# A change to a kernel

A Trainium2 kernel in Tile. Each change is traced through the code before it is run; then its result is given, and at the end why.

## The inputs

From the reference program:

~~~python
D_MODEL = 1024
BATCH = 1
SEQ = 512
DEPTH = 2
GRID_W = 64
CTX_LEN = 256
N_HEADS = 16
HEAD_DIM = D_MODEL // N_HEADS
NA_ROWS = 8
NA_COLS = 16
CONV_WIDTH = 3
FFN_HIDDEN = -(-8 * D_MODEL // (3 * 256)) * 256
EPS = 1e-6
NEG_INF = -1e30
kernel_name = "hybrid_conv_natten_prefix_dit"
_drawn_inputs = setup_inputs
def setup_inputs(seed: int = 0) -> dict:
    key = jax.random.key(seed)
    ks = jax.random.split(key, 18)
    D = D_MODEL
    n_conv = (DEPTH + 1) // 2
    n_attn = DEPTH // 2
    def nrm(k, shape):
        return jax.random.normal(k, shape, jnp.float32)
    def lin(k, shape, fan_in, gain=1.0):
        return nrm(k, shape) * (gain * fan_in ** -0.5)
    def norm_gain(k, shape):
        return 1.0 + 0.05 * nrm(k, shape)
    return {
        "x": nrm(ks[0], (BATCH, SEQ, D)),
        "c": nrm(ks[1], (BATCH, D)),
        "ctx": nrm(ks[2], (BATCH, CTX_LEN, D)),
        "c_ctx": nrm(ks[3], (D,)),
        "w_ada": lin(ks[4], (DEPTH, D, 6 * D), D, 0.5),
        "b_ada": 0.02 * nrm(ks[5], (DEPTH, 6 * D)),
        "norm_mix": norm_gain(ks[6], (DEPTH, D)),
        "norm_ffn": norm_gain(ks[7], (DEPTH, D)),
        "conv_w_in": lin(ks[8], (n_conv, D, 3 * D), D),
        "conv_w": lin(ks[9], (n_conv, CONV_WIDTH, D), CONV_WIDTH),
        "conv_w_out": lin(ks[10], (n_conv, D, D), D),
        "attn_w_qkv": lin(ks[11], (n_attn, D, 3 * D), D),
        "attn_q_norm": norm_gain(ks[12], (n_attn, HEAD_DIM)),
        "attn_k_norm": norm_gain(ks[13], (n_attn, HEAD_DIM)),
        "attn_rpb": 0.02 * nrm(ks[14], (n_attn, N_HEADS, 2 * NA_ROWS - 1, 2 * NA_COLS - 1)),
        "attn_w_out": lin(ks[15], (n_attn, D, D), D),
        "ffn_w_in": lin(ks[16], (DEPTH, D, 2 * FFN_HIDDEN), D),
        "ffn_w_out": lin(ks[17], (DEPTH, FFN_HIDDEN, D), FFN_HIDDEN),
    }
def setup_inputs(seed=0):
    import zlib
    import numpy as np
    out = dict(_drawn_inputs(seed))
    spreads = {}
    factors = {'ctx': 2.89, 'norm_ffn': 2.809, 'attn_q_norm': 8.0, 'attn_k_norm': 8.0, 'attn_rpb': 200.0}
    for name, (base, spread) in spreads.items():
        noise = np.random.default_rng([zlib.crc32(name.encode()), seed]).standard_normal(out[name].shape)
        drawn = base * np.exp(spread * noise) if base else spread * noise
        out[name] = __import__('jax').numpy.asarray(drawn.astype(out[name].dtype))
    for name, factor in factors.items():
        out[name] = (out[name] * factor).astype(out[name].dtype)
    return out
~~~

## The kernel

This version passes the check below. Parts that the changes do not touch are left out, as marked.

~~~python
from contextlib import ExitStack, nullcontext
import numpy as np
import concourse.bass as bass
import concourse.tile as tile
from concourse import mybir
from concourse._compat import with_exitstack
F32 = mybir.dt.float32
F32R = mybir.dt.float32r
AF = mybir.ActivationFunctionType
ALU = mybir.AluOpType
AX = mybir.AxisListType
P = 128
D = 1024
KT = D // P
NX = 512
NC = 256
NH = 16
HD = 64
HID = 2816
HT = HID // P
EPS = 1e-6
BIG = 1e30
V_BADA, V_NMIX, V_NFFN, V_CONV, V_C, V_CC, V_QN, V_KN = 0, 96, 112, 128, 152, 160, 168, 169
V_N = 170
C_ID, C_IND, C_SEL, C_MASK = 0, 128, 160, 288
MASK_AT = {0: (0, 192), 1: (192, 256), 2: (192, 256), 3: (448, 192)}
C_N = C_MASK + 640
# ... lines 28 to 44 left out
):
    nc = tc.nc
    const = ctx.enter_context(tc.tile_pool(name="const", bufs=1))
    xr = ctx.enter_context(tc.tile_pool(name="xr", bufs=1))
    hx = ctx.enter_context(tc.tile_pool(name="hx", bufs=1))
    wp = ctx.enter_context(tc.tile_pool(name="wp", bufs=3))
    nrm = ctx.enter_context(tc.tile_pool(name="nrm", bufs=2))
    psum = ctx.enter_context(tc.tile_pool(name="psum", bufs=1, space=bass.MemoryType.PSUM))
    rings, turn = {}, {}
    def deal(**uses):
        rings.clear()
        rings.update(uses)
    def bank(use, name):
        ring = rings[use]
        turn[use] = turn.get(use, -1) + 1
        return psum.tile([P, 512], F32, name=name, tag=f"b{ring[turn[use] % len(ring)]}")
    vt = const.tile([P, V_N], F32, name="vt")
    nc.sync.dma_start(out=vt, in_=vec)
    ct = const.tile([P, C_N], F32, name="ct")
# ... lines 64 to 66 left out
    sel = const.tile([P, P], F32R, name="sel")
    nc.vector.tensor_copy(out=sel, in_=ct[:, C_SEL:C_SEL + P])
    ones = const.tile([P, 32], F32, name="ones")
    nc.vector.memset(ones, 1.0)
    ones2 = const.tile([P, 2, 32], F32, name="ones2")
# ... lines 72 to 74 left out
    eps = const.tile([P, 1], F32, name="eps")
    nc.vector.memset(eps, EPS)
    pick = const.tile([P, 4, P], F32, name="pick")
# ... lines 78 to 80 left out
    cs = const.tile([P, KT, 32], F32, name="cs")
# ... lines 82 to 84 left out
    mod = [const.tile([P, 2, 48], F32, name=f"mod{i}") for i in range(2)]
    gains = {(0, 0): const.tile([P, 2, KT], F32, name="gain00")}
    x_t = [xr.tile([P, NX], F32, name=f"x{f}") for f in range(KT)]
    cc = [xr.tile([P, NX], F32, name=f"c{f}", tag=f"o{f}") for f in range(KT // 2)]
    c_t = [cc[f % 4][:, f // 4 * NC:(f // 4 + 1) * NC] for f in range(KT)]
    class Group:
        def __init__(self, key, tiles, cond, c0, n):
            self.key, self.cond, self.c0, self.n = key, cond, c0, n
            self.tiles = [t[:, c0:c0 + n] for t in tiles]
        def of(self, operand):
            return [[t[:, self.c0:self.c0 + self.n] for t in part] for part in operand]
    X, C = Group("x", x_t, 0, 0, NX), Group("c", c_t, 1, 0, NC)
    XA, XB = Group("x", x_t, 0, 0, NX // 2), Group("x", x_t, 0, NX // 2, NX // 2)
    FULL = {"x": X, "c": C}
    def in_order(inst):
        return tc.keep_in_program_order(inst)
    def load_set():
        return tc.keep_in_program_order(nc.scalar.add_instruction(mybir.InstLoadActFuncSet(
            name=nc.get_next_instruction_name(), engine=mybir.EngineType.Activation, act_func_set_id=6)))
    def behind(inst, prev):
        tc.add_manual_dep(inst, prev.name, mybir.DependencyInfo(
            mybir.DependencyClass.NoSync, mybir.DependencyReason.DATA), reason="order")
    def split(hi, lo, src, after=None, ordered=False):
        pinned = in_order if ordered else lambda m: m
        a = pinned(nc.scalar.copy(out=hi, in_=src))
        b = pinned(nc.vector.tensor_tensor(out=lo, in0=src, in1=hi.bitcast(F32), op=ALU.subtract))
        if after is not None:
            behind(a.ins, after[0])
            behind(b.ins, after[1])
    hold = {}
    class Stream:
        def __init__(self, items, ahead=1):
            self.items, self.ahead, self.i, self.done, self.blocks = items, ahead, 0, [], {}
            self.hold = dict(hold)
            hold.clear()
        def _emit(self):
            key, half, src, nk, wide = self.items[len(self.done)]
            if key not in self.blocks:
                raw = wp.tile([P, 2048], F32, name="raw", tag="raw")
# ... lines 124 to 128 left out
            wh = wp.tile([P, 8 * P], F32R, name="wh", tag="wh")
            wl = wp.tile([P, 8 * P], F32R, name="wl", tag="wl")
# ... lines 131 to 133 left out
            self.done.append([(wh_v[:, k, :], wl_v[:, k, :]) for k in range(nk)])
        def next(self):
            while len(self.done) < min(len(self.items), self.i + 1 + self.ahead):
                self._emit()
            w = self.done[self.i]
            self.done[self.i] = None
            self.i += 1
            return w
    def block(key, w, r0, nk, c0):
        src = w[r0:r0 + nk * P, c0:c0 + 256].rearrange("(k p) c -> p k c", p=P)
        return [(key, half, src, nk, 256) for half in range(2)]
    def single(key, w, r0, nk, c0):
        return [(key, 0, w[r0:r0 + nk * P, c0:c0 + P].rearrange("(k p) c -> p k c", p=P), nk, P)]
    def mm3_steps(outs, ws, hi, lo, step=0, first=True, last=True):
        nk = len(hi)
        for k in range(nk):
# ... lines 150 to 161 left out
    mm3_steps.begun, mm3_steps.pin, mm3_steps.pin_all = [], False, False
    def mm3(outs, ws, hi, lo, hooks=None, first=True, last=True):
        mm3_steps.begun = []
        for k in mm3_steps(outs, ws, hi, lo, 1 if hooks else 0, first, last):
            if hooks and k in hooks:
                hooks[k]()
                mm3_steps.pin = True
    class Ada:
        def __init__(self, pool):
            self.pool = pool
            self.steps = [(i, q, half) for i in range(2) for q in range(4 if i == 0 else 0, 12) for half in range(2)]
            self.pos, self.todo = 0, None
        def first_load(self, k0, n, part):
            nk = 8 // n
            raw = wp.tile([P, 2048], F32, name="raw", tag="raw")
            raw = raw.rearrange("p (k w c) -> p k w c", k=nk, w=2)
            for w in range(2):
                c0 = w * D + k0 * P
                in_order(nc.sync.dma_start(
                    out=raw[:, :, w, :], in_=w_ada[0, part * nk * P:(part + 1) * nk * P, c0:c0 + n * P].rearrange(
                        "(k p) c -> p k c", p=P)))
            return raw
        def first_sum(self, n, part, raw, between=None):
            nk, wd = 8 // n, n // 2 * P
            if part == 0:
                self.ps = bank("ada", "ada_ps")
            for j in range(4):
                for k in range(part * nk, part * nk + nk):
                    kk = k - part * nk
                    if between is not None and j == 2 and kk == 0:
                        between()
                    in_order(nc.tensor.matmul(
                        self.ps[32 * j:32 * j + 32, :wd], cs[:, k, :], raw[:, kk, j // 2, j % 2 * wd:(j % 2 + 1) * wd],
                        start=(k == 0), stop=(k == KT - 1)))
        def first_finish(self, k0, n):
            wd = n // 2 * P
            row = nrm.tile([P, 512], F32, name="row", tag="row", bufs=1)
# ... lines 199 to 204 left out
            def cols(v):
                return v.rearrange("p (w k) -> p w k", w=2)[:, :, k0:k0 + n].rearrange("p w (j s) -> p w j s", j=2)
# ... lines 207 to 212 left out
        def step(self, n=1):
            for _ in range(n):
                if self.pos < len(self.steps):
                    self._step(*self.steps[self.pos])
                    self.pos += 1
        def _step(self, i, q, half):
            raw = wp.tile([P, 2048], F32, name="raw", tag="raw")
# ... lines 220 to 223 left out
            if half == 0:
                self.flush()
                self.acc = [self.pool.tile([P, 512], F32, name=f"aa{c}", tag=f"aa{c}", bufs=1) for c in range(1 + both)]
            for kk in range(4):
                k = half * 4 + kk
                for c in range(1 + both):
# ... lines 230 to 239 left out
                    else:
                        pr = nrm.tile([P, 512], F32, name="pr", tag="t")
# ... lines 242 to 259 left out
        def finish(self, i, g):
            row = nrm.tile([P, 512], F32, name="row", tag="row", bufs=1)
# ... lines 262 to 276 left out
            gt = const.tile([P, 2, KT], F32, name=f"gain{i}{which}")
# ... lines 278 to 282 left out
    def modv(i, cond, which, f):
        return mod[i][:, cond, which * 8 + f:which * 8 + f + 1]
    def newton(v, y):
        nc.vector.tensor_tensor(out=v, in0=v, in1=y, op=ALU.mult)
        nc.vector.scalar_tensor_tensor(out=v, in0=v, scalar=-0.5, in1=y, op0=ALU.mult, op1=ALU.mult)
        return nc.vector.scalar_tensor_tensor(out=y, in0=v, scalar=1.5, in1=y, op0=ALU.add, op1=ALU.mult)
    def rsqrt(v, y):
        nc.scalar.activation(out=y, in_=v, func=AF.Ln)
        nc.scalar.activation(out=y, in_=y, func=AF.Exp, scale=-0.5)
        newton(v, y)
    def operand(key):
        n = FULL[key].n
        return [[hx.tile([P, n], F32R, name=f"h{key}{part}{f}", tag=f"h{key}{part}{f}") for f in range(KT)]
                for part in "hl"]
    class Norm:
        def __init__(self, grp, i, which, slot, apart=1):
            self.grp, self.i, self.which, self.slot, self.apart, self.parts = grp, i, which, slot, apart, []
            self.a = nrm.tile([P, grp.n], F32, name=f"acc{slot}", tag=f"acc{slot}", bufs=1)
            self.bc, self.done = None, {}
        def square(self, f, eng):
# ... lines 303 to 309 left out
            sq = nrm.tile([P, NX], F32, name="sq", tag="sq")[:, :n]
# ... lines 311 to 318 left out
        def stats(self, use="mm", ordered=True, urgent=False):
            ch = self.grp.n // 4
            v = nrm.tile([P, P], F32, name="v", tag="v", bufs=1)[:, :ch]
            self.y = nrm.tile([P, P], F32, name="y", tag="y", bufs=1)[:, :ch]
            with tc.high_priority() if urgent else nullcontext():
                st = bank(use, "st")
                for p, part in enumerate([self.a] + self.parts):
                    for j in range(4):
                        m = nc.tensor.matmul(st[32 * j:32 * j + 32, 0:ch], ones, part[:, j * ch:(j + 1) * ch],
                                             start=(p == 0), stop=(p == self.apart))
                        if ordered:
                            tc.keep_in_program_order(m)
                nc.vector.tensor_scalar(out=v, in0=st[:, 0:ch], scalar1=1.0 / D, scalar2=EPS,
                                        op0=ALU.mult, op1=ALU.add)
                nc.scalar.activation(out=self.y, in_=st[:, 0:ch], func=AF.Ln, scale=1.0 / D, bias=eps)
                e = nc.scalar.activation(out=self.y, in_=self.y, func=AF.Exp, scale=-0.5)
                self.ready = (e.ins, newton(v, self.y).ins)
        def spread(self, use="mm", ordered=True):
            ch = self.grp.n // 4
            self.bc = bank(use, "bc")
            for j in range(4):
                m = nc.tensor.matmul(self.bc[:, j * ch:(j + 1) * ch], pick[:, j, :], self.y, start=True, stop=True)
                if ordered:
                    tc.keep_in_program_order(m)
        def apply(self, out, use="mm", ordered=True, urgent=False, tiles=range(KT)):
            grp, i, which = self.grp, self.i, self.which
            n, cond = grp.n, grp.cond
            his, los = grp.of(out)
            with tc.high_priority() if urgent else nullcontext():
                if self.bc is None:
                    self.spread(use, ordered)
                bc = self.bc
                for f in tiles:
                    t = nrm.tile([P, NX], F32, name="t", tag="t")[:, :n]
                    sh = modv(i, cond, 3 * which, f)
                    nc.vector.scalar_tensor_tensor(out=t, in0=grp.tiles[f], scalar=gains[(i, which)][:, cond, f:f + 1],
                                                   in1=bc[:, :n], op0=ALU.mult, op1=ALU.mult)
                    a = nc.scalar.activation(out=his[f], in_=t, func=AF.Identity, bias=sh)
                    b = nc.vector.scalar_tensor_tensor(out=los[f], in0=t, scalar=sh, in1=his[f].bitcast(F32),
                                                       op0=ALU.add, op1=ALU.subtract)
                    self.done[f] = (a.ins, b.ins)
    def residual_tile(i, gate, f, grp, w, src, norm, hooks=None):
        hi, lo = grp.of(src)
        ps = bank("mm", "ps")[:, :grp.n]
        mm3([ps], [w], hi, lo, hooks)
        residual_add(i, gate, f, grp, ps, norm)
    def residual_add(i, gate, f, grp, ps, norm):
        nc.vector.scalar_tensor_tensor(out=grp.tiles[f], in0=ps, scalar=modv(i, grp.cond, gate, f),
                                       in1=grp.tiles[f], op0=ALU.mult, op1=ALU.add)
        if norm is not None:
            norm.square(f, nc.gpsimd)
    def residual(stream, i, gate, groups, srcs, norms=None, out=None, use="ada"):
        tail = 2 if len(groups) == 2 and norms else 0
        ws = {}
        for f in range(KT):
            ws[f] = stream.next()
            for g, grp in enumerate(groups):
                if g == 0 or f < KT - tail:
                    residual_tile(i, gate, f, grp, ws[f], srcs[g], norms and norms[g])
        if not tail:
            return
        mm3_steps.pin_all = True
        for f, hooks in ((KT - 2, {5: lambda: norms[0].stats(use, urgent=True)}), (KT - 1, {3: lambda: norms[0].spread(use)})):
            residual_tile(i, gate, f, groups[1], ws[f], srcs[1], norms[1], hooks)
        mm3_steps.pin_all = False
        norms[0].apply(out, use, urgent=True)
        hold.update({1: norms[0].ready, 2: norms[0].done[3]})
    def swiglu(tmp, ap_, i, groups, hs, chunks, ada=None, begin=None, norms=None, out=None, end=None):
        w_in, w_out = ffn_w_in[i], ffn_w_out[i]
        items, t0 = [], 0
        for ci, n_t in enumerate(chunks):
            for pr in range(n_t // 2):
                c = (t0 + 2 * pr) * P
                g = block(((ci, pr), "g"), w_in, 0, KT, c)
                u = block(((ci, pr), "u"), w_in, 0, KT, HID + c)
                items += [g[0], u[0], g[1], u[1]]
            for fp in range(KT // 2):
# ... lines 396 to 398 left out
        def gate(g, pg, pu, srcs):
            n = groups[g].n
            sg = tmp.tile([P, NX], F32, name="sg", tag="ta")[:, :n]
            nc.scalar.activation(out=sg, in_=pg[:, :n], func=AF.Silu)
            nc.vector.tensor_tensor(out=sg, in0=pu[:, :n], in1=sg, op=ALU.mult)
            ah = ap_.tile([P, n], F32R, name=f"ah{g}", tag=f"ah{g}")
            al = ap_.tile([P, n], F32R, name=f"al{g}", tag=f"al{g}")
            split(ah, al, sg)
            srcs[g][0].append(ah)
            srcs[g][1].append(al)
        for ci, n_t in enumerate(chunks):
            srcs = [([], []) for _ in groups]
            tt = 0
            if ci == 0 and begin is not None:
                ws = [st.next() for _ in range(2)]
                pss, prev = {}, {}
                def in_turn(g):
                    for m in mm3_steps.begun if g in prev else ():
                        behind(m, prev[g])
                    prev[g] = mm3_steps.last
                for g, sub, hooks, hooks3 in begin:
                    c0, c1 = sub.c0, sub.c0 + sub.n
                    if g not in pss:
                        pss[g] = [bank("mm", "ps") for _ in range(3)]
                    mm3_steps.pin_all = c0 == 0 and g == 0
                    mm3([p[:, c0:c1] for p in pss[g][:2]], ws[:2], *sub.of(hs[g]), hooks)
                    mm3_steps.pin_all = False
                    in_turn(g)
                    if c1 == groups[g].n:
                        gate(g, pss[g][0], pss[g][1], srcs)
                    if c0 == 0:
                        if len(ws) < 3:
                            ws.append(st.next())
                        grp = groups[g]
                        if grp.n == sub.n:
                            mm3([pss[g][2][:, :grp.n]], [ws[2]], *grp.of(hs[g]), hooks3)
                if begin[0][1].n < groups[0].n:
                    mm3([pss[0][2]], [ws[2]], *groups[0].of(hs[0]))
                if ada is not None:
                    ada.flush()
                wu = st.next()
                for g, grp in enumerate(groups):
                    pu = bank("mm", "ps")
                    mm3([pu[:, :grp.n]], [wu], *grp.of(hs[g]))
                    gate(g, pss[g][2], pu, srcs)
                tt = 2
                if ada is not None:
                    ada.step(2)
            while tt < n_t:
                wg, wu = st.next(), st.next()
                for g, grp in enumerate(groups):
                    pg, pu = bank("mm", "ps"), bank("mm", "ps")
                    hi, lo = grp.of(hs[g])
                    mm3([pg[:, :grp.n]], [wg], hi, lo)
                    if ada is not None and g == 0 and tt > 2:
                        ada.flush()
                    mm3([pu[:, :grp.n]], [wu], hi, lo)
# ... lines 456 to 458 left out
                tt += 1
            last = ci == len(chunks) - 1
            if last and end is not None:
                norms, out = end()
            residual(st, i, 5, groups, srcs, norms if last else None, out)
    deal(mm=list(range(6)), aux=[6], ada=[7])
    with ExitStack() as l0:
        tmp = l0.enter_context(tc.tile_pool(name="tmp0", bufs=2))
        ap0 = l0.enter_context(tc.tile_pool(name="ap0", bufs=8))
        ada = Ada(tmp)
        load_set()
        nX, nC = Norm(X, 0, 0, 0), Norm(C, 0, 0, 1)
        w_in = conv_w_in[0]
        items = []
        for pr in range(1, KT // 2):
            c, u, b = [block((pr, part), w_in, 0, KT, part * D + pr * 256) for part in (1, 2, 0)]
            items += [c[0], u[0], b[0], c[1], u[1], b[1]]
        for pr in range(KT // 2):
            items += block((("o", pr), ""), conv_w_out[0], 0, KT, pr * 256)
        st = Stream(items)
        hs = [operand("x"), operand("c")]
        groups = [X, C]
        srcs = [([], []), ([], [])]
        def conv(g, grp, f, pc, pu, pb):
            n, pad = grp.n, 8 if g == 0 else 1
            cg = tmp.tile([P, NX], F32, name="cg", tag="ta")[:, :n]
            nc.scalar.copy(out=cg, in_=pc)
            z = tmp.tile([P, NX + 16], F32, name="z", tag="tb")[:, :n + 2 * pad]
            nc.vector.tensor_tensor(out=z[:, pad:pad + n], in0=pu, in1=cg, op=ALU.mult)
            nc.gpsimd.memset(z[:, 0:1], 0.0)
            nc.gpsimd.memset(z[:, n + 2 * pad - 1:n + 2 * pad], 0.0)
            if g == 0:
                nc.gpsimd.tensor_copy(out=z[:, 1:8], in_=z[:, pad + n - 8:pad + n - 1])
                nc.gpsimd.tensor_copy(out=z[:, pad + n:pad + n + 7], in_=z[:, pad + 1:pad + 8])
            wv = [vt[:, V_CONV + j * KT + f:V_CONV + j * KT + f + 1] for j in range(3)]
            a = tmp.tile([P, NX], F32, name="a", tag="ta")[:, :n]
# ... lines 495 to 499 left out
            ah = ap0.tile([P, n], F32R, name=f"ah{g}", tag=f"ah{g}")
            al = ap0.tile([P, n], F32R, name=f"al{g}", tag=f"al{g}")
            split(ah, al, a)
            srcs[g][0].append(ah)
            srcs[g][1].append(al)
        def first_weights(q, j):
            part = (1, 2, 0)[j]
            if q < 2:
                raw = wp.tile([P, 8 * P], F32, name="fraw", tag="wh" if q == 0 else "wl")
            elif j == 2:
                raw = tmp.tile([P, 512], F32, name="fraw", tag=f"aa{q - 2}", bufs=1)
            elif q == 2:
                raw = tmp.tile([P, NX], F32, name="fraw", tag="ta")
            else:
                raw = tmp.tile([P, NX + 16], F32, name="fraw", tag="tb")
# ... lines 515 to 518 left out
            if q < 2:
                wh, wl = (ap0.tile([P, NX], F32R, name=nm, tag=nm) for nm in ("ah0", "al0"))
            else:
                if q == 2:
                    late[j] = [wp.tile([P, 8 * P], F32R, name=nm, tag=nm) for nm in ("wh", "wl")]
# ... lines 524 to 539 left out
        mm3_steps.pin_all = True
# ... lines 541 to 564 left out
            def products(j, hooks=None):
                w = [half[k0:k0 + 2] for half in ws[j]]
                mm3(pss[j], w, *[part[k0:k0 + 2] for part in hs[0]], hooks, q == 0, q == 3)
# ... lines 568 to 577 left out
        mm3_steps.pin_all = False
        nC.apply(hs[1], urgent=True)
# ... lines 580 to 588 left out
        for f in range(2, KT):
            pss = [[bank("mm", "ps")[:, :grp.n] for _ in range(3)] for grp in groups]
            for j in range(3):
                w = st.next()
                for g, grp in enumerate(groups):
                    mm3([pss[g][j]], [w], *grp.of(hs[g]))
                if j == 0:
                    ada.flush()
            for g, grp in enumerate(groups):
                conv(g, grp, f, *pss[g])
            ada.step(4 if f == 3 else 2)
        ada.flush()
        norms, hs = [Norm(X, 0, 1, 0), Norm(C, 0, 1, 1)], [operand("x"), operand("c")]
        residual(st, 0, 2, groups, srcs, norms, hs[0])
        norms1, hs1 = [], [operand("x"), operand("c")]
        def end():
            ada.flush()
            load_set()
            norms1.extend([Norm(X, 1, 0, 0), Norm(C, 1, 0, 1)])
            return norms1, hs1[0]
        nC = norms[1]
        swiglu(tmp, ap0, 0, groups, hs, (6, 8, 8), ada,
               [(0, X, {4: nC.stats}, {1: lambda: nC.apply(hs[1])}), (1, C, None, None)], end=end)
    deal(mm=[0, 1, 2], s=[3, 4], tp=[5, 6], op=[7])
    NK = NC + NX + 64
    with ExitStack() as l1:
        pa = l1.enter_context(tc.tile_pool(name="pa", bufs=2))
        po = l1.enter_context(tc.tile_pool(name="po", bufs=1))
# ... lines 617 to 619 left out
        sqc = nrm.tile([P, NX], F32, name="sqc", tag="acc0", bufs=1)
        nc.gpsimd.memset(sqc, 0.0)
        w = attn_w_qkv[0]
        items = []
        for pr in range(KT // 2):
            q, k, v = [block((pr, part), w, 0, KT, part * D + pr * 256) for part in range(3)]
            items += [q[0], k[0], v[0], q[1], k[1], v[1]]
        for pr in range(KT // 2):
            items += block((("o", pr), ""), attn_w_out[0], 0, KT - 2, pr * 256)
        st = Stream(items)
        def project(pr, r):
            wq, wk, wv = st.next(), st.next(), st.next() if pr else None
            q_sb = pa.tile([P, NX], F32, name="q_sb", tag="q_sb", bufs=1)
            k_sb = pa.tile([P, NC + NX], F32, name="k_sb", tag="k_sb", bufs=1)
            v_sb = pa.tile([P, NC + NX], F32, name="v_sb", tag="v_sb", bufs=1)
            r.update(q_sb=q_sb, k_sb=k_sb, v_sb=v_sb)
            bias = pa.tile([P, 2, 256], F32, name="bias", tag="bias", bufs=1)
            nc.scalar.dma_start(out=bias, in_=rpb[2 * pr:2 * pr + 2].rearrange("h q k -> q h k"))
            def take(ps, n, dst, gain, sq):
                if sq is None:
                    nc.scalar.copy(out=dst, in_=ps[:, :n])
                    return
                nc.scalar.activation(out=sq[:, :n], in_=ps[:, :n], func=AF.Square)
                nc.scalar.activation(out=dst, in_=ps[:, :n], func=AF.Copy, scale=gain)
            sq_q = nrm.tile([P, NX], F32, name="sq", tag="sq")
            sq_k = nrm.tile([P, NX], F32, name="sq", tag="sq")
            jobs = [(wq, NX, q_sb, g8, sq_q), (wk, NX, k_sb[:, NC:], kn, sq_k), (wv, NX, v_sb[:, NC:], None, None)]
            if pr == 0:
                pss = [bank("mm", "ps") for _ in range(3)]
                nC = norms1[1]
                mm3_steps.pin_all = True
                mm3(pss[:2], [wq, wk], *hs1[0], {4: lambda: nC.stats("tp")})
                mm3_steps.pin_all = False
                wv = st.next()
                mm3(pss[2:], [wv], *hs1[0], {1: lambda: nC.apply(hs1[1], "tp")})
                jobs[2] = (wv,) + jobs[2][1:]
                for ps, (_, n, dst, gain, sq) in zip(pss, jobs):
                    take(ps, n, dst, gain, sq)
                yield None
            else:
                for wt, n, dst, gain, sq in jobs:
                    ps = bank("mm", "ps")
                    yield from mm3_steps([ps], [wt], *hs1[0], 2)
                    take(ps, n, dst, gain, sq)
                    yield None
            for wt, n, dst, gain, sq in ((wk, NC, k_sb[:, :NC], kn, sqc), (wv, NC, v_sb[:, :NC], None, None)):
                ps = bank("mm", "ps")
                yield from mm3_steps([ps[:, :n]], [wt], *hs1[1], 4)
                take(ps, n, dst, gain, sq)
                yield None
            stt = bank("mm", "stt")
            for row, sq in ((0, sq_q), (32, sq_k), (64, sqc)):
                nc.tensor.matmul(stt[row:row + 32, :], ind, sq, start=True, stop=True)
            v = nrm.tile([P, 512], F32, name="rv", tag="row", bufs=1)[0:96]
            nc.vector.tensor_scalar(out=v, in0=stt[0:96, :], scalar1=1.0 / HD, scalar2=EPS, op0=ALU.mult, op1=ALU.add)
            r["v"] = v
            nb = pa.tile([P, 2, 640], F32, name="nb", tag="nb", bufs=1)
            for a in range(2):
                for b, lo in ((0, 64), (1, 0), (3, 0)):
                    m0, ln = MASK_AT[b]
                    nc.gpsimd.tensor_tensor(out=nb[:, a, m0:m0 + ln], in0=ct[:, C_MASK + m0:C_MASK + m0 + ln],
                                            in1=bias[:, a, lo:lo + ln], op=ALU.subtract)
            r["nb"] = nb
        def operands(r):
            q_sb, k_sb, v_sb, v = r["q_sb"], r["k_sb"], r["v_sb"], r["v"]
            y = nrm.tile([P, 512], F32, name="ry", tag="t")[0:96]
            nc.scalar.activation(out=y, in_=v, func=AF.Ln)
            nc.scalar.activation(out=y, in_=y, func=AF.Exp, scale=-0.5)
            newton(v, y)
            yh = nrm.tile([P, 512], F32R, name="yh", tag="row", bufs=1)[0:96]
            yl = nrm.tile([P, 512], F32R, name="yl", tag="t")[0:96]
            split(yh, yl, y)
            vv = pa.tile([P, 6, P], F32, name="vv", tag="vv")
            t1 = bank("mm", "t1")
            vx = v_sb[:, NC:]
            edge = nrm.tile([P, P], F32, name="edge", tag="v", bufs=1)
            nc.gpsimd.tensor_copy(out=edge[:, 0:64], in_=vx[:, 0:64])
            nc.gpsimd.tensor_copy(out=edge[:, 64:128], in_=vx[:, NX - 64:NX])
            for s in range(3):
                nc.tensor.transpose(out=t1[:, s * P:(s + 1) * P], in_=vx[:, 64 + s * P:64 + (s + 1) * P], identity=ident)
            nc.tensor.transpose(out=t1[:, 3 * P:4 * P], in_=edge, identity=ident)
            nc.scalar.copy(out=vv[:, 0:4, :].rearrange("p a b -> p (a b)"), in_=t1)
            t2 = bank("mm", "t2")
            for s in range(2):
                nc.tensor.transpose(out=t2[:, s * P:(s + 1) * P], in_=v_sb[:, s * P:(s + 1) * P], identity=ident)
            nc.vector.tensor_copy(out=vv[:, 4:6, :].rearrange("p a b -> p (a b)"), in_=t2[:, 0:2 * P])
            yield
            for row, n, dst in ((0, NX, q_sb), (32, NX, k_sb[:, NC:]), (64, NC, k_sb[:, :NC])):
                bc = bank("mm", "bc")
                nc.tensor.matmul(bc[:, :n], sel[row:row + 32, :], yh[row:row + 32, :n], start=True, stop=False)
                nc.tensor.matmul(bc[:, :n], sel[row:row + 32, :], yl[row:row + 32, :n], start=False, stop=True)
                nc.vector.tensor_tensor(out=dst, in0=dst, in1=bc[:, :n], op=ALU.mult)
            yield
            qs = [pa.tile([P, NX], F32R, name=f"qs{a}", tag=f"qs{a}") for a in range(2)]
            kh = [pa.tile([P, NK], F32R, name=f"kh{a}", tag=f"kh{a}") for a in range(2)]
            kl = pa.tile([P, NK], F32R, name="kl", tag="kl")
            nk = NC + NX
            for a in range(2):
                own, oth = slice(64 * a, 64 * a + 64), slice(64 - 64 * a, 128 - 64 * a)
                nc.scalar.copy(out=qs[a][own], in_=q_sb[own])
                nc.vector.tensor_tensor(out=qs[a][oth], in0=q_sb[own], in1=qs[a][own].bitcast(F32), op=ALU.subtract)
                nc.scalar.copy(out=kh[a][own, :nk], in_=k_sb[own])
                nc.gpsimd.tensor_copy(out=kh[a][oth, :nk], in_=k_sb[own])
                nc.vector.tensor_tensor(out=kl[own, :nk], in0=k_sb[own], in1=kh[a][own, :nk].bitcast(F32), op=ALU.subtract)
                nc.gpsimd.memset(kh[a][:, nk:].bitcast(F32), 0.0)
            nc.gpsimd.memset(kl[:, nk:].bitcast(F32), 0.0)
            r["ops"] = (qs, kh, kl, vv, r["nb"])
        def keys(t, w0):
            return bass.AP(tensor=t.tensor, offset=t.offset, ap=[t.ap[0], [w0, 2], [1, 256]])
        def scores(r, b, a):
            qs, kh, kl, vv, nb = r["ops"]
            w0 = NC + max(0, P * b - 64)
            m0, ln = MASK_AT[b]
            tot = NC + ln
            own = slice(64 * a, 64 * a + 64)
            bs = slice(b * P, (b + 1) * P)
            s = bank("s", "s")
            nc.tensor.matmul(s, qs[a][:, bs], keys(kh[a], w0), start=True, stop=False)
            nc.tensor.matmul(s, qs[a][own, bs], keys(kl[own], w0), start=False, stop=True)
            mn = pa.tile([P, 4], F32, name="mn", tag="mn", bufs=4)
            nc.vector.tensor_reduce(out=mn[:, 0:1], in_=s[:, 0:NC], op=ALU.min, axis=AX.X)
            nc.vector.tensor_tensor_reduce(out=s[:, NC:tot], in0=s[:, NC:tot], in1=nb[:, a, m0:m0 + ln],
                                           scale=1.0, scalar=mn[:, 0:1], op0=ALU.add, op1=ALU.min,
                                           accum_out=mn[:, 1:2])
            pt = pa.tile([P, 512], F32, name="pt", tag="pt")
            nc.scalar.activation(out=pt[:, :tot], in_=s[:, :tot], func=AF.Exp, scale=-1.0, bias=mn[:, 1:2],
                                 accum_out=mn[:, 2:3])
            nc.vector.reciprocal(out=mn[:, 3:4], in_=mn[:, 2:3])
            nc.vector.tensor_scalar(out=pt[:, :tot], in0=pt[:, :tot], scalar1=mn[:, 3:4], scalar2=None, op0=ALU.mult)
            return pt
        def mean(r, b, a, pt, op_):
            vv = r["ops"][3]
            own = slice(64 * a, 64 * a + 64)
            tp = bank("tp", "tp")
            tps = pa.tile([P, 512], F32, name="tps", tag="tps")
            if b == 0:
                tl = [(0, 0, P, 4), (P, 0, P, 5), (NC + 64, 0, P, 0), (NC, 0, 64, 3)]
            elif b == 3:
                tl = [(0, 0, P, 4), (P, 0, P, 5), (NC, 0, P, 2), (NC + 64, 64, P, 3)]
            else:
                tl = [(0, 0, P, 4), (P, 0, P, 5), (NC, 0, P, b - 1), (NC + P, 0, P, b)]
            for j, (c0, p0, p1, vi) in enumerate(tl):
                nc.tensor.transpose(out=tp[0:p1, j * P:(j + 1) * P], in_=pt[:, c0:c0 + p1], identity=ident)
            if b == 0:
                nc.scalar.copy(out=tps[:, 0:3 * P], in_=tp[:, 0:3 * P])
                nc.scalar.copy(out=tps[0:64, 3 * P:4 * P], in_=tp[0:64, 3 * P:4 * P])
            else:
                nc.scalar.copy(out=tps, in_=tp)
            for j, (c0, p0, p1, vi) in enumerate(tl):
                nc.tensor.matmul(op_[own, 0:P], vv[p0:p1, vi, own], tps[p0:p1, j * P:(j + 1) * P],
                                 start=(j == 0), stop=(j == 3))
        def drain(gen):
            for _ in gen:
                pass
        o_t, osrc = [], [[], []]
        def split_o(f, c0=0, c1=NX):
            if c0 == 0:
                for part, lst in zip("hl", osrc):
                    lst.append(hx.tile([P, NX], F32R, name=f"hx{part}{f}", tag=f"hx{part}{f}"))
            split(osrc[0][f][:, c0:c1], osrc[1][f][:, c0:c1], o_t[f][:, c0:c1])
        last, norms = [], []
        def load_last():
            raw = wp.tile([P, 2048], F32, name="raw", tag="raw").rearrange("p (k c) -> p k c", k=2)
            nc.sync.dma_start(out=raw, in_=attn_w_out[0, (KT - 2) * P:KT * P, :].rearrange("(k p) c -> p k c", p=P))
            for k in range(2):
                for c in range(4):
                    hi, lo = (hx.tile([P, NC], F32R, name=f"hc{part}{4 * k + c}", tag=f"hc{part}{4 * k + c}")
                              for part in "hl")
                    split(hi, lo, raw[:, k, c * 256:(c + 1) * 256], ordered=True)
                    last.append((hi, lo))
        def out_last(g, grp):
            for f in range(KT):
                w = [[t[:, f % 2 * P:(f % 2 + 1) * P] for t in last[4 * k + f // 2]] for k in range(2)]
                residual_tile(1, 2, f, grp, w, [part[KT - 2:] for part in osrc], norms[g])
                yield
        def out_first():
            for f in range(KT):
                ps = bank("mm", "ps")
                yield from mm3_steps([ps], [st.next()], osrc[0][:KT - 2], osrc[1][:KT - 2], 2)
                residual_add(1, 2, f, X, ps, None)
                yield None
        r, nxt = {}, {}
        drain(project(0, r))
        o_t += [(xr if f < 4 else po).tile([P, NX], F32, name=f"o{f}", tag=f"o{f}") for f in range(KT)]
        first, prj = operands(r), project(1, nxt)
        for g in [first, prj, first, prj, prj, first]:
            next(g, None)
        drain(prj)
        outs = out_first()
        for pr in range(KT):
            after = {}
            ops = operands(nxt) if pr + 1 < KT else iter(())
            if pr == KT - 2:
                for f in range(KT - 2):
                    split_o(f)
            if pr == KT - 1:
                split_o(KT - 2)
                load_last()
                norms += [Norm(XA, 1, 1, 0, 2), Norm(XB, 1, 1, 1, 2)]
                out_a = out_last(0, XA)
            prj = project(pr + 2, after) if pr + 2 < KT else outs
            side = [ops, prj, ops, prj, prj, ops] + [prj] * (17 if pr + 2 < KT else 9)
            if pr == KT - 1:
                side = [prj] * 12 + [out_a] * KT
            pos = 0
            cur = r
            def fill(upto):
                nonlocal pos
                while pos < min(upto, len(side)):
                    next(side[pos], None)
                    pos += 1
            units = [(b, a) for b in range(4) for a in range(2)]
            pts = {}
            op_ = None
            for u in range(len(units) + 1):
                if u < len(units):
                    pts[u] = scores(cur, *units[u])
                if u > 0:
                    b, a = units[u - 1]
                    if a == 0:
                        op_ = bank("op", "op")
                    mean(cur, b, a, pts.pop(u - 1), op_)
                    if a == 1:
                        nc.vector.tensor_copy(out=o_t[pr][:, b * P:(b + 1) * P], in_=op_[:, 0:P])
                        if pr == KT - 1 and b % 2 == 1:
                            split_o(pr, (b - 1) * P, (b + 1) * P)
                fill(2 * (u + 1) + u // 2)
            fill(len(side))
            r, nxt = nxt, after
        hs = [operand("x")]
        deal(mm=list(range(8)))
        norms[0].stats(urgent=True)
        for f, _ in enumerate(out_last(1, XB)):
            if f == 4:
                norms[0].spread()
        norms[0].apply(hs[0], urgent=True)
    with ExitStack() as l2:
        tmp = l2.enter_context(tc.tile_pool(name="tmp2", bufs=3))
        ap2 = l2.enter_context(tc.tile_pool(name="ap2", bufs=10))
        nB = norms[1]
        swiglu(tmp, ap2, 1, [X], hs, (8, 8, 6),
               begin=[(0, XA, {3: nB.stats, 6: lambda: nB.apply(hs[0])}, None), (0, XB, None, None)])
        for f in range(KT):
            nc.scalar.dma_start(out=outT[f * P:(f + 1) * P, :], in_=x_t[f])
def _const_table():
    t = np.zeros((P, C_N), np.float32)
    t[:, C_ID:C_ID + P] = np.eye(P)
    t[0:64, C_IND] = 1.0
    t[64:128, C_IND + 1] = 1.0
    for g in range(3):
        t[32 * g, C_SEL:C_SEL + 64] = 1.0
        t[32 * g + 1, C_SEL + 64:C_SEL + 128] = 1.0
    qc = np.arange(P) // 8
    for b, (m0, ln) in MASK_AT.items():
        kc = np.arange(ln) // 8 + max(0, 16 * b - 8)
        start = np.clip(qc + 16 * b - 8, 0, 48)[:, None]
        ok = (kc[None] >= start) & (kc[None] < start + 16)
        t[:, C_MASK + m0:C_MASK + m0 + ln] = np.where(ok, 0.0, BIG)
    return t
def _feat(a):
    return a.reshape(-1, P).T
def kernel(x, c, ctx, c_ctx, w_ada, b_ada, norm_mix, norm_ffn, conv_w_in, conv_w, conv_w_out,
           attn_w_qkv, attn_q_norm, attn_k_norm, attn_rpb, attn_w_out, ffn_w_in, ffn_w_out):
    import concourse.bacc as _bacc
    import concourse.tile as _tile
    from concourse.bass_utils import run_bass_kernel_spmd as _run
    f = np.asarray
    xT = f(x)[0].reshape(8, 64, D).transpose(2, 1, 0).reshape(D, NX)
    vec = np.concatenate([
        _feat(f(b_ada)), _feat(f(norm_mix)), _feat(f(norm_ffn)), _feat(f(conv_w)), _feat(f(c)), _feat(f(c_ctx)),
        np.tile(f(attn_q_norm)[0], 2)[:, None], np.tile(f(attn_k_norm)[0], 2)[:, None]], axis=1)
# ... lines 891 to 899 left out
    for name, a in ins.items():
        a = np.ascontiguousarray(a)
        arrays[f"in_{name}_dram"] = a
        args.append(nc.dram_tensor(f"in_{name}_dram", a.shape, mybir.dt.from_np(a.dtype), kind="ExternalInput").ap())
    args.append(nc.dram_tensor("out_0_dram", (D, NX), F32, kind="ExternalOutput").ap())
    with _tile.TileContext(nc, schedule_with_timeline_sim=True) as tc:
        dit_kernel(tc, *args)
    r = _run(nc, [arrays], core_ids=[0])
# ... lines 908 to 910 left out
~~~

## The check

Each version is built for the chip and then run in the instruction-level simulator with its race detector on. The run must end, and the outputs must be finite and agree with the reference within bounds. A version can fail by a data race, a semaphore race, a deadlock, NaN or inf, wrong values, a read of memory that it has not written, or a refusal by the build. The simulator fills memory that was never written with NaN and refuses most reads of bytes that still belong to an earlier tile. Tile gives a tile its slot at its first write; tiles of one tag take their slots in the order in which the code first writes them, while other ready work may be reordered; a deadlock over slots is found when the kernel is built.

## Change 1, to the kernel above

~~~diff
--- before.py
+++ after.py
@@ -420,7 +420,7 @@
                     c0, c1 = sub.c0, sub.c0 + sub.n
                     if g not in pss:
                         pss[g] = [bank("mm", "ps") for _ in range(3)]
-                    mm3_steps.pin_all = c0 == 0 and g == 0
+                    mm3_steps.pin_all = g == 0 and sub.n == NX
                     mm3([p[:, c0:c1] for p in pss[g][:2]], ws[:2], *sub.of(hs[g]), hooks)
                     mm3_steps.pin_all = False
                     in_turn(g)
@@ -774,8 +774,12 @@
         o_t, osrc = [], [[], []]
         def split_o(f, c0=0, c1=NX):
             if c0 == 0:
-                for part, lst in zip("hl", osrc):
-                    lst.append(hx.tile([P, NX], F32R, name=f"hx{part}{f}", tag=f"hx{part}{f}"))
+                for p, lst in enumerate(osrc):
+                    if f < KT - 2:
+                        lst.append(hx.tile([P, NX], F32R, name=f"hx{'hl'[p]}{f}", tag=f"hx{'hl'[p]}{f}"))
+                    else:
+                        tag, n = (("q_sb", NX), ("k_sb", NC + NX), ("v_sb", NC + NX), ("bias", NX))[2 * (f - KT + 2) + p]
+                        lst.append(pa.tile([P, n], F32R, name=f"os{p}{f}", tag=tag, bufs=1)[:, :NX])
             split(osrc[0][f][:, c0:c1], osrc[1][f][:, c0:c1], o_t[f][:, c0:c1])
         last, norms = [], []
         def load_last():
@@ -805,54 +809,52 @@
         for g in [first, prj, first, prj, prj, first]:
             next(g, None)
         drain(prj)
-        outs = out_first()
-        for pr in range(KT):
-            after = {}
-            ops = operands(nxt) if pr + 1 < KT else iter(())
-            if pr == KT - 2:
-                for f in range(KT - 2):
-                    split_o(f)
-            if pr == KT - 1:
-                split_o(KT - 2)
-                load_last()
-                norms += [Norm(XA, 1, 1, 0, 2), Norm(XB, 1, 1, 1, 2)]
-                out_a = out_last(0, XA)
-            prj = project(pr + 2, after) if pr + 2 < KT else outs
-            side = [ops, prj, ops, prj, prj, ops] + [prj] * (17 if pr + 2 < KT else 9)
-            if pr == KT - 1:
-                side = [prj] * 12 + [out_a] * KT
-            pos = 0
-            cur = r
-            def fill(upto):
-                nonlocal pos
-                while pos < min(upto, len(side)):
+        def run(units, side, pace):
+            pts, op_, pos = {}, {}, 0
+            for u in range(len(units) + 1):
+                if u < len(units):
+                    pts[u] = scores(pairs[units[u][0]], *units[u][1:])
+                if u > 0:
+                    pr, b, a = units[u - 1]
+                    if a == 0:
+                        op_ = bank("op", "op")
+                    mean(pairs[pr], b, a, pts.pop(u - 1), op_)
+                    if a == 1:
+                        nc.vector.tensor_copy(out=o_t[pr][:, b * P:(b + 1) * P], in_=op_[:, 0:P])
+                        if pr >= KT - 2 and b % 2 == 1:
+                            split_o(pr, (b - 1) * P, (b + 1) * P)
+                while pos < min(pace(u), len(side)):
                     next(side[pos], None)
                     pos += 1
-            units = [(b, a) for b in range(4) for a in range(2)]
-            pts = {}
-            op_ = None
-            for u in range(len(units) + 1):
-                if u < len(units):
-                    pts[u] = scores(cur, *units[u])
-                if u > 0:
-                    b, a = units[u - 1]
-                    if a == 0:
-                        op_ = bank("op", "op")
-                    mean(cur, b, a, pts.pop(u - 1), op_)
-                    if a == 1:
-                        nc.vector.tensor_copy(out=o_t[pr][:, b * P:(b + 1) * P], in_=op_[:, 0:P])
-                        if pr == KT - 1 and b % 2 == 1:
-                            split_o(pr, (b - 1) * P, (b + 1) * P)
-                fill(2 * (u + 1) + u // 2)
-            fill(len(side))
-            r, nxt = nxt, after
-        hs = [operand("x")]
+            for g in side[pos:]:
+                next(g, None)
+        pairs = {0: r, 1: nxt}
+        for pr in range(KT - 2):
+            pairs[pr + 2] = {}
+            ops, prj = operands(pairs[pr + 1]), project(pr + 2, pairs[pr + 2])
+            run([(pr, b, a) for b in range(4) for a in range(2)], [ops, prj, ops, prj, prj, ops] + [prj] * 17,
+                lambda u: 2 * (u + 1) + u // 2)
+            del pairs[pr]
+        for f in range(KT - 2):
+            split_o(f)
+        load_last()
+        norms += [Norm(XA, 1, 1, 0, 2), Norm(XB, 1, 1, 1, 2)]
+        hs = []
+        def after_a():
+            yield from out_last(0, XA)
+            norms[0].stats()
+            yield
+            norms[0].spread()
+            yield
+            hs.append(operand("x"))
+            for f in range(KT):
+                norms[0].apply(hs[0], tiles=[f])
+                yield
+        ops, outs, nxt = operands(pairs[KT - 1]), out_first(), after_a()
+        run([(pr, 2 * h + b, a) for h in range(2) for pr in (KT - 2, KT - 1) for b in range(2) for a in range(2)],
+            [ops, outs, ops, outs, outs, ops] + [outs] * 21 + [nxt] * 19, lambda u: 5 * (u + 1) // 2)
         deal(mm=list(range(8)))
-        norms[0].stats(urgent=True)
-        for f, _ in enumerate(out_last(1, XB)):
-            if f == 4:
-                norms[0].spread()
-        norms[0].apply(hs[0], urgent=True)
+        drain(out_last(1, XB))
     with ExitStack() as l2:
         tmp = l2.enter_context(tc.tile_pool(name="tmp2", bufs=3))
         ap2 = l2.enter_context(tc.tile_pool(name="ap2", bufs=10))
~~~

### Trace

1. Hunks in order.
- swiglu: `pin_all` becomes `g == 0 and sub.n == NX`. It touches only the pinning of TensorE order.
- split_o: tiles for f = 6, 7 move from hx tags to the pa tags `q_sb`, `k_sb`, `v_sb`, `bias`, all with bufs=1.
- Main attention loop: replaced by `run(units, side, pace)`. Pairs 0 to 5 run alone; pairs 6 and 7 are interleaved by halves. This touches banks s=[3,4], tp=[5,6], op=[7], mm=[0,1,2] and tags qs, kh, kl, vv, nb, mn, pt, tps.
- Tail: `load_last`, the norms and `out_last(0, XA)` move ahead. The stats, spread and apply of norm 0 become side work in `after_a`. `out_last(1, XB)` is drained last.

2. Pinning. In layer 0, X has sub.n = 512, so it is pinned as before, and C has g = 1, so it is not. In layer 1, XA has n = 256 and was pinned; now it is not. Pinning restricts only program order, and Tile still tracks the data dependencies. The body of mm3_steps is partly left out, so its exact use of the flag is not visible. No value changes in the printed lines.

3. New tags in split_o. f=6, p=0 gives index 0, `q_sb`, 512; p=1 gives `k_sb`, 768. f=7 gives `v_sb`, 768, and `bias`, 512 (the earlier tile is [P,2,256], also 512 words). Each is cut by `[:, :NX]`, so all four operands are [128,512] F32R, and no tag grows.
Does pair 7 still need its q_sb when split_o(6) first writes? Side work starts `[ops, outs, ops, outs, outs, ops]` with pace 5(u+1)//2, giving 2, 5, 7 for u = 0, 1, 2. The third `ops` sits at position 5, so operands(7) ends at u = 2. The first split_o(6) follows the mean of unit 3, at u = 4. The readers of q_sb, k_sb and v_sb precede it in the code, and bias is read only in project(7). These reuses order themselves.

4. Does `pairs[7]["ops"]` exist when scores first asks? Unit 4 is (7,0,0), and scores runs at u = 4. `r["ops"] = (qs, kh, kl, vv, r["nb"])` was set at u = 2, so there is no missing key. qs, kh, kl and vv have the pool's bufs=2, so pairs 6 and 7 can both be live there.

5. Is every other per-pair tile able to live twice? The last field is nb: `nb = pa.tile([P, 2, 640], F32, name="nb", tag="nb", bufs=1)`. It has one slot. project(7) writes nb of pair 7 by `nc.gpsimd.tensor_tensor(out=nb[:, a, m0:m0 + ln], ...)` during the run of pair 5. Those writes need the slot, which passes on only after the last reader of pair 6's nb.

6. How did the earlier order manage with one slot? There too project(pr+2) is written in the code before scores of pair pr+1. The nb write simply waits until pair pr+1 has run all eight units, and nothing among those eight units needs the later nb. Pair pr+2's scores come after all of them. So the early write is harmless, and the single slot passes from pair to pair.

7. The new order by hand: `for h in range(2) for pr in (KT - 2, KT - 1) for b in range(2) for a in range(2)`.
- u 0..3: pair 6, b 0, 1.
- u 4..7: pair 7, b 0, 1.
- u 8..11: pair 6, b 2, 3.
- u 12..15: pair 7, b 2, 3.
Pair 6's nb is read in every unit by `in1=nb[:, a, m0:m0 + ln]`, so its last reader is u = 11, (6,3,1). Pair 7's nb is needed at u = 4.

8. Could the scheduler run units 8..11 ahead of units 4..7? Each scores call takes `s = bank("s", "s")`, from ring [3, 4], and psum has bufs=1 per tag. The units alternate between two banks. Bank assignment in the ring goes by call order, and the tiles of one tag are first written in code order.
- Units 4, 6, 8 and 10 share one bank; units 5, 7, 9 and 11 share the other.
- Unit 4's `nc.tensor.matmul(s, qs[a][:, bs], ...)` does not need nb, so it can take its bank. Its `tensor_tensor_reduce` reads nb of pair 7, and the later Exp reads s after that.
- Unit 4's s tile cannot be released until those run.
- Unit 8's s must wait for units 4 and 6 in that bank; unit 9's must wait for 5 and 7.

9. Closing the cycle: nb(7) write → waits for release of nb(6) → waits for the reads in units 8..11 → wait for bank b3 or b4 → waits for release by units 4..7 → wait for nb(7). Every edge is a slot or data dependency that no reordering removes. Even if unit 4's matmul had not run, unit 8 could not write the tag before it.

10. Is there an escape through another nb slot or a rewritten mask? No hunk alters the bufs of nb, and project is printed in full. All values of b use nb, b = 2 through the shared entry (192, 256). mn (bufs=4) and pt (bufs=2) also order later units behind the stuck ones, so they add to the cycle.

11. Remaining places. split_o(0..5) waits for hs1[0] to be released by the projections, whose matmuls are earlier and do not need nb. load_last takes hc tags from hs1[1], read last by project(7)'s matmuls; its pinned splits depend on nothing in the interleaved run. In after_a, spread leaves bc in one mm bank while eight applies run, and `self.bc` is kept across calls. It begins only after out_last(0, XA), and that group needs the columns 0..255 of split_o(6) and split_o(7). `hs` is appended before the first apply and read by swiglu after the drain. XB's residual tiles run after deal resets mm to eight banks. None of these closes the cycle in step 9 or forestalls it.

12. Weighing. The slot cycle on nb is independent of timing and would be met while the schedule is built, before any value could be wrong. No operand refusal or out-of-range access was seen ahead of it. The expected outcome is a deadlock over slots, with the gpsimd writes of pair 7's nb and the s banks of units 4 to 11 waiting on each other.

Verdict before the run: it deadlocks (chance of passing: 4 in 100).

### Result

The version deadlocked.

~~~text
DeadlockException: Deadlock detected!
Tile nb_10377 (needed by I-10378, InstTensorTensor from kernel.py::680) is waiting for a slot of tag 'nb' (without tag= or offset=, a tile's tag is its name) of pool 'pa' (bufs=1); all of that tag's slots are held by nb_9978.
Tile s_10725 (needed by I-10726, InstMatmult from kernel.py::737) is waiting for a slot of tag 'b3' of pool 'psum' (bufs=1); all of that tag's slots are held by s_10637.
Tile s_10765 (needed by I-10766, InstMatmult from kernel.py::737) is waiting for a slot of tag 'b4' of pool 'psum' (bufs=1); all of that tag's slots are held by s_10676.
Tile ps_11011 (needed by I-11012, InstMatmult from kernel.py::152) is waiting for a slot of tag 'b1' of pool 'psum' (bufs=1); all of that tag's slots are held by ps_10956.
Tile ps_11022 (needed by I-11023, InstMatmult from kernel.py::152) is waiting for a slot of tag 'b2' of pool 'psum' (bufs=1); all of that tag's slots are held by ps_10965.
Tile wh_11435 (needed by I-11437, InstTensorCopy from kernel.py::109) is waiting for a slot of tag 'wh' (without tag= or offset=, a tile's tag is its name) of pool 'wp' (bufs=3); all of that tag's slots are held by wh_11312, wh_11318, wh_11322.
Tile ps_11055 (needed by I-11056, InstMatmult from kernel.py::152) is waiting for a slot of tag 'b0' of pool 'psum' (bufs=1); all of that tag's slots are held by ps_10976.
Tile raw_11627 (needed by I-11628, InstDMACopy from kernel.py::125) is waiting for a slot of tag 'raw' (without tag= or offset=, a tile's tag is its name) of pool 'wp' (bufs=3); all of that tag's slots are held by raw_11316, raw_11518, raw_11556.
If the tiles on a line above must be live at the same time, raise bufs= for their tag or give some of them another tag.
  line 907, in kernel: with _tile.TileContext(nc, schedule_with_timeline_sim=True) as tc:
~~~

## Trying a fix

Step 9 found this: `nb_10377` is pair 7's mask, `nb_9978` pair 6's, and `s_10725` and `s_10765` are scores stuck on banks 3 and 4. Pair 7 needs its own slot; borrowing a `raw` slot, 5120 of 8192 bytes, avoids enlarging `pa`.

~~~diff
--- before.py
+++ after.py
@@ -674,5 +674,8 @@
             nc.vector.tensor_scalar(out=v, in0=stt[0:96, :], scalar1=1.0 / HD, scalar2=EPS, op0=ALU.mult, op1=ALU.add)
             r["v"] = v
-            nb = pa.tile([P, 2, 640], F32, name="nb", tag="nb", bufs=1)
+            if pr == KT - 1:
+                nb = wp.tile([P, 2, 640], F32, name="nb", tag="raw")
+            else:
+                nb = pa.tile([P, 2, 640], F32, name="nb", tag="nb", bufs=1)
             for a in range(2):
                 for b, lo in ((0, 64), (1, 0), (3, 0)):
~~~

Pair 7's mask no longer waits for pair 6's, so units 4 to 7 can finish and release banks 3 and 4. No pool grows. The new risk is that the weight stream and `load_last` have two `raw` slots until unit 15, but none of the scores waits for a later weight block, so those slots should keep passing on. A hidden fault in the rebuilt tail remains possible. Chance of passing: 80 in 100.

The patched version passed the check.

The run confirms that a separate slot for pair 7's mask ends the deadlock and that two remaining `raw` slots suffice here; the patched version was not run on a chip. The patch cures the fault and keeps the interleaving, giving up one `raw` slot of weight prefetch until pair 7's last scores. `bufs=2` on `nb` would be 5120 bytes more, a fit that no run tested.

## Why change 1 failed

The rule, given under The check, is that tiles of one tag are first written in code order. A one-slot tag therefore passes to its next tile only after every read of the tile before it, and no reordering escapes that.

Before the change, all eight units of a pair ran before the next pair's first, so a pair's mask was read for the last time before the next pair's mask was needed.

On a chip. The build stops while the instructions are being ordered, so no program exists and nothing reaches a chip.

The trace in hindsight. The forecast was right, and step 9 decided it; steps 5 to 8 gave its parts. Step 2 rested partly on the left-out body of mm3_steps, and said so. The deadlock itself did not test the moved tail of step 11, since ordering stopped first; the patched version keeps that tail as the change wrote it, and passes.

To carry over. When a change interleaves work that used to run one unit after another, list every tag that has fewer slots than the interleaved units keep live at once. Check whether a use of the earlier tile waits, through data, another tag's slots or a pinned order, for work that needs the later tile; if it does, and all of that tag's slots are held by such tiles, the slots deadlock.
